# A change to a kernel

A Trainium2 kernel in Tile. Each change is traced through the code before it is run; then its result is given, and at the end why.

## The inputs

From the reference program:

~~~python
D_MODEL = 1024
BATCH = 1
SEQ = 256
DEPTH = 1
MIX_WIDTH = 256
CONV_K = 3
GMLP_GROUPS = 4
GMLP_CHUNK = 128
HEAD_DIM = 64
SB_HEADS = MIX_WIDTH // HEAD_DIM
FOX_HEADS = MIX_WIDTH // HEAD_DIM
Q_BLOCK = 128
N_BRANCH = 4
FFN_HIDDEN = -(-8 * D_MODEL // (3 * 256)) * 256
EPS = 1e-6
IN_SPLIT_SIZES = (MIX_WIDTH, MIX_WIDTH, MIX_WIDTH, 2 * MIX_WIDTH, MIX_WIDTH, MIX_WIDTH, MIX_WIDTH,
                  MIX_WIDTH, MIX_WIDTH, MIX_WIDTH, FOX_HEADS, N_BRANCH * D_MODEL)
N_IN = sum(IN_SPLIT_SIZES)
GRID_W = 64
CTX_LEN = 256
N_HEADS = 8
HEAD_DIM_2 = D_MODEL // 16
QK_W = N_HEADS * 2 * HEAD_DIM_2
V_W = N_HEADS * 2 * HEAD_DIM_2
ATTN_SCALE = HEAD_DIM_2 ** -0.5
ROT_FREQS = HEAD_DIM_2 // 4
ROPE_BASE = 10000.0
LAMBDA_STD = 0.1
F_GROUPS = 4
F_GROUP_DIM = D_MODEL // 8
F_W = F_GROUPS * F_GROUP_DIM
Q_OFF = 0
K_OFF = Q_OFF + QK_W
V_OFF = K_OFF + QK_W
F_OFF = V_OFF + V_W
GA_OFF = F_OFF + F_W
GF_OFF = GA_OFF + D_MODEL
PROJ_W = GF_OFF + D_MODEL
N_GROUPS = 4
def setup_inputs(seed=0):
    out = dict(first_inputs(seed))
    for name, value in second_inputs(seed + 1).items():
        if name != "x":
            out[name + "_2"] = value
    return out
def setup_inputs(seed=0):
    import zlib
    import numpy as np
    out = dict(_drawn_inputs(seed))
    spreads = {}
    factors = {'gmlp_ln_g': 5.027,
     'gmlp_ln_b': 8.0,
     'fox_q_norm_g': 7.164,
     'fox_k_norm_g': 6.886,
     'b_mod_2': 3.91,
     'norm1_g_2': 8.0,
     'norm2_g_2': 7.775,
     'lam_q1_2': 64.0,
     'lam_k1_2': 64.0,
     'lam_q2_2': 6.037,
     'lam_k2_2': 5.57,
     'subln_g_2': 8.0,
     'b_router_group_2': 8.0,
     'b_router_expert_2': 8.0,
     'final_g_2': 8.15}
    for name, (base, spread) in spreads.items():
        noise = np.random.default_rng([zlib.crc32(name.encode()), seed]).standard_normal(out[name].shape)
        drawn = base * np.exp(spread * noise) if base else spread * noise
        out[name] = __import__('jax').numpy.asarray(drawn.astype(out[name].dtype))
    for name, factor in factors.items():
        out[name] = (out[name] * factor).astype(out[name].dtype)
    return out
~~~

## The kernel

This version passes the check below. Parts that the changes do not touch are left out, as marked.

~~~python
import math
from contextlib import ExitStack
import numpy as np
import concourse.bass as bass
import concourse.tile as tile
from concourse import mybir
F32 = mybir.dt.float32
F32R = mybir.dt.float32r
BF = mybir.dt.bfloat16
I32 = mybir.dt.int32
AF = mybir.ActivationFunctionType
OP = mybir.AluOpType
AX = mybir.AxisListType
PSUM = bass.MemoryType.PSUM
EPS = 1e-6
D = 1024
# ... lines 17 to 23 stand in the diff
    parts = []
    parts.append(np.eye(128))
    parts.append((p[None, :] < p[:, None]).astype(np.float64))
    parts.append((p[:, None] <= p[None, :]).astype(np.float64))
    fm = float(np.finfo(np.float32).max)
    parts.append(np.where(p[None, :] <= p[:, None], fm, -fm))
    parts.append(np.broadcast_to(np.arange(CAP)[None, :], (128, CAP)))
    parts.append((p[:, None] < p[None, :]).astype(np.float64))
    ad = 2 * np.pi * ((p[:, None] * p[None, :]) % 128) / 128
    parts.append(np.concatenate([np.cos(ad), np.sin(ad)], 1) / math.sqrt(128))
    n = np.arange(256)
    an = 2 * np.pi * ((n[:, None] * n[None, :]) % 256) / 256
    cn = (np.cos(an) / 16.0).reshape(2, 128, 256).transpose(1, 0, 2).reshape(128, 512)
    sn = (-np.sin(an) / 16.0).reshape(2, 128, 256).transpose(1, 0, 2).reshape(128, 512)
    parts += [cn, sn]
    f32 = np.float32
    inv = (f32(1.0) / (f32(10000.0) ** (np.arange(16, dtype=f32) / f32(16)))).astype(f32)
# ... lines 41 to 46 left out
    parts.append(rp)
# ... lines 48 to 51 left out
def laid_out(v):
# ... lines 53 to 60 left out
    rows = [v[n] for n, _ in ROWS]
    return {"cols": np.ascontiguousarray(np.concatenate(cols, 1)),
            "rows": np.concatenate([np.asarray(r).reshape(-1) for r in rows])}
COLS = {"ident": (0, 128), "norm_mix_g": (128, 8), "norm_ffn_g": (136, 8), "norm1_g_2": (144, 8), "norm2_g_2": (152, 8),
# ... lines 65 to 70 left out
def body(tc, ins, consts, out, dbg=None, cap=CAP):
    nc = tc.nc
    ctx = ExitStack()
    E = ctx.enter_context
    g = {k: v for k, v in ins.items()}
    dbg = dbg or {}
    cst = E(tc.tile_pool(name="cst", bufs=1))
    raw = E(tc.tile_pool(name="raw", bufs=4))
    hl = E(tc.tile_pool(name="hl", bufs=4))
    pa = E(tc.tile_pool(name="pa", bufs=4, space=PSUM))
    px = E(tc.tile_pool(name="px", bufs=4, space=PSUM))
    def f32(ap):
        return ap.bitcast(F32)
    def A4():
        return pa.tile([128, 512], F32, name="acc")
    def X4(parts=128):
        return px.tile([128, 512], F32, name="aux")
# ... lines 88 to 90 left out
    mm = nc.tensor.matmul
# ... lines 92 to 95 left out
    def act(o, i, f=AF.Copy, **k):
        return nc.scalar.activation(o, i, f, **k)
    tt = nc.vector.tensor_tensor
    ts = nc.vector.tensor_scalar
    stt = nc.vector.scalar_tensor_tensor
    def split(src, hi, lo, scale=None):
        if scale is None:
            act(hi, src)
            tt(lo, src, f32(hi), op=OP.subtract)
        else:
            return act(hi, src, scale=scale), stt(lo, src, scale, f32(hi), op0=OP.mult, op1=OP.subtract)
    xt = cst.tile([128, 2, D], F32, name="xt")
    pk = cst.tile([128, COLS["wr"][0]], F32, name="pk")
    ck = cst.tile([128, COFF[C_DD] - 128], F32, name="ck")
    def cc_(i):
        return ck[:, COFF[i] - 128:COFF[i + 1] - 128]
    def pc(nm):
        return pk[:, COLS[nm][0]:COLS[nm][0] + COLS[nm][1]]
    with tc.high_priority(offset=4 * PRIO):
# ... lines 115 to 117 left out
    ident = pc("ident")
# ... lines 119 to 122 left out
    def col(nm, j):
        return pc(nm)[:, j:j + 1]
    mhalf = cst.tile([128, 32], F32, name="mhalf")
    nc.gpsimd.memset(mhalf, -0.5)
    ones = cst.tile([128, 128], F32, name="ones")
# ... lines 128 to 131 left out
    def rms_rstd(src, nm, junk):
        ss = cst.tile([128, 2], F32, name="ss" + nm)
        act(ta(junk, 0), ta(src, 0), AF.Square, accum_out=ss[:, 0:1])
        stt(ta(junk, 1), ta(src, 1), 1.0, ta(src, 1), op0=OP.mult, op1=OP.mult, accum_out=ss[:, 1:2])
        ms = cst.tile([128, 2], F32, name="ms" + nm)
        rs = cst.tile([128, 2], F32, name="rs" + nm)
        for c in ((slice(0, 1), slice(1, 2)) if nm == "m" else (slice(0, 2),)):
            ts(ms[:, c], ss[:, c], 1.0 / D, EPS, op0=OP.mult, op1=OP.add)
            first[0] = rsqrt(rs[:, c], ms[:, c])
        return rs
    def norm_T(src, nm, A, B, hi, lo, T=None, inplace=False):
        own = ExitStack()
        done = []
        if T is None:
            pool = own.enter_context(tc.tile_pool(name="nrm", bufs=1, reuse_waits="tile"))
            def T(name, shape, dt=F32, bufs=2):
                return pool.tile(shape, dt, name=name, bufs=bufs)
        if inplace:
            xn = src
            rs = rms_rstd(src, nm, [T("mw", [128, D]) for _ in range(2)])
        else:
            xn = [T("xn", [128, D]) for _ in range(2)]
            rs = rms_rstd(src, nm, xn)
        for t in range(2):
            ts(xn[t], ta(src, t), rs[:, t:t + 1], None, op0=OP.mult)
        for kt in range(8):
            p = X4()
            for t in range(2):
                nc.tensor.transpose(p[:, t * 128:t * 128 + 128], xn[t][:, kt * 128:kt * 128 + 128], ident)
            if B is None:
                done.append(split(p[:, :256], ka(hi, kt), ka(lo, kt), scale=A(kt)))
            else:
                y = T("yT", [128, 256], bufs=2)
                act(y, p[:, :256], AF.Identity, scale=A(kt), bias=B(kt))
                split(y, ka(hi, kt), ka(lo, kt))
        own.close()
        return done
    ring = [lambda: raw.tile([128, 2048], F32, name="raw")] * 4
    prio = [0]
    after = []
    class W:
        def __init__(self, rv, width):
            a = rv.shape[1]
            self.sa = max(1, 1024 // width)
# ... lines 176 to 185 stand in the diff
                            st.enter_context(tc.issue_after(x.ins))
                    act(h, rv[:, a0:a0 + n])
                    tt(l, rv[:, a0:a0 + n], f32(h), op=OP.subtract)
                self.h.append(h)
                self.l.append(l)
        def __call__(self, k, cs=slice(None)):
            i, r = divmod(k, self.sa)
            return self.h[i][:, r, cs], self.l[i][:, r, cs]
    def fetch(parts, width, r=None):
        a = parts[0][0].shape[1]
        with tc.high_priority(offset=prio[0]):
            if r is None:
                ring.append(ring.pop(0))
                r = ring[-1]()
            rv = r[:, :a * width].rearrange("p (a n) -> p a n", a=a)
            for ap, c0 in parts:
                nc.sync.dma_start(rv[:, :, c0:c0 + ap.shape[2]], ap)
        return rv
    def wload(parts, width, split_=True, rv=None):
        rv = fetch(parts, width) if rv is None else rv
        with tc.high_priority(offset=prio[0]):
            return W(rv, width) if split_ else rv
    def mm3(ps, L, R, start, stop):
        (lh, ll), (rh, rl) = L, R
        mm(ps, lh, rh, start=start, stop=False, skip_group_check=True)
        mm(ps, lh, rl, start=False, stop=False, skip_group_check=True)
        mm(ps, ll, rh, start=False, stop=stop, skip_group_check=True)
    def kview(ap):
        return ap.rearrange("(k p) n -> p k n", p=128)
# ... lines 215 to 220 left out
    def tok_steps(X, view, specs, width, nk=8, cut=None):
        xh, xl = X
        ps = [A4() for _ in range(2)]
        kt = 0
        per = cut or (2048 // width if width in (256, 512, 1024) else 4)
        while kt < nk:
            n = min(per, nk - kt)
            w_ = wload([(view[:, kt:kt + n, c0:c0 + w], o) for c0, w, o in specs], width)
            ks = [(k, t) for k in range(n) for t in range(2)]
            if kt + n == nk:
                ks.sort(key=lambda x: x[1])
            for i, (k, t) in enumerate(ks):
                s = slice(t * 128, t * 128 + 128)
                mm3(ps[t][:, :width], (ka(xh, kt + k)[:, s], ka(xl, kt + k)[:, s]), w_(k),
# ... lines 235 to 240 left out
    def feat_steps(X, view, c0, nk=8):
        xh, xl = X
        ps = [A4() for _ in range(2)]
        for kt in range(0, nk, 4):
            w_ = wload([(view[:, kt:kt + 4, c0:c0 + 512], 0)], 512)
            for k in range(4):
                for j in range(4):
                    js = slice(j * 128, j * 128 + 128)
                    mm3(ps[j // 2][:, (j % 2) * 256:(j % 2) * 256 + 256], w_(k, js),
# ... lines 250 to 264 left out
    ctmp = cst.tile([128, 2, 8], F32, name="ctmp")
    act(ctmp, csil, AF.Tanh, scale=0.5)
    stt(csil, ctmp, 1.0, csil, op0=OP.add, op1=OP.mult)
# ... lines 268 to 271 left out
    def mod_acc(ch, T):
# ... lines 273 to 280 left out
        for kt in range(0, 8, n):
            r = T("mw", [128, n, 512])
            nc.sync.dma_start(r, wm[:, kt:kt + n, ch * 512:ch * 512 + 512])
            for v in range(2 if ch < 4 else 1):
                ac = mods[ch, v]
                for k in range(kt, kt + n):
                    w, c = r[:, k - kt], csil[:, v, k:k + 1]
                    if k == 0:
                        act(ac, w, scale=c)
                    elif v:
                        pr = T("pr", [128, 512])
                        act(pr, w, scale=c)
                        nc.gpsimd.tensor_tensor(ac, ac, pr, op=OP.add)
                    else:
                        stt(ac, w, c, ac, op0=OP.mult, op1=OP.add)
    def mod_fin(ch, T):
        for v in range(2 if ch < 4 else 1):
            ac = mods.pop((ch, v))
# ... lines 299 to 304 left out
            if ch < 4 or 6 <= ch < 10:
                p = X4()
                for j in range(4):
                    nc.tensor.transpose(p[:, j * 128:j * 128 + 128], ac[:, j * 128:j * 128 + 128], ident)
                o = v * 48 + ch * 4
                md = T("md", [128, 4], bufs=2)
                nc.vector.tensor_reduce(md, p.rearrange("p (j k) -> p j k", j=4), axis=AX.X, op=OP.add)
                tt(modc[:, o:o + 4], modc[:, o:o + 4], md, op=OP.add)
    def acol(nm, o, dst):
        stt(dst, modc[:, o:o + 8], 1.0, pc(nm), op0=OP.add, op1=OP.mult)
    A1 = cst.tile([128, 8], F32, name="A1")
    AC = cst.tile([128, 8], F32, name="AC")
    A2c = cst.tile([128, 8], F32, name="A2c")
    def c1(t, j):
        return t[:, j:j + 1]
    xh = cst.tile([128, 8, S], F32R, name="xh")
    xl = cst.tile([128, 8, S], F32R, name="xl")
    X = (xh, xl)
    with tc.high_priority(offset=3 * PRIO):
        done = norm_T(xt, "m", lambda k: col("norm_mix_g", k), None, xh, xl)
    prio[0] = PRIO
# ... lines 326 to 333 stand in the diff
    with tc.issue_after(first[0].ins):
        nc.gpsimd.tensor_copy(trib, cc_(C_TRIS))
        nc.gpsimd.tensor_copy(identb, ident)
        nc.gpsimd.memset(oneb, 1.0)
    wv = kview(g["w_in"][0])
    w2v = kview(g["w_in_2"][0])
    cx_ = E(tc.tile_pool(name="cx", bufs=1))
    ch_ = cx_.tile([128, 8, S], F32R, name="ch")
    cl_ = cx_.tile([128, 8, S], F32R, name="cl")
    with tc.tile_pool(name="mix", bufs=1, reuse_waits="tile") as mx:
        def T(name, shape, dt=F32, bufs=1):
            n = int(np.prod(shape[1:])) * 4
            if 1536 < n <= 2080 and name not in ("ac", "pr"):
                return mx.tile(shape, dt, name=name, tag="m2", bufs=15)
            if name in ("ac", "mw", "ct", "pr"):
                return mx.tile(shape, dt, name=name, bufs=2)
            return mx.tile(shape, dt, name=name, bufs=bufs)
# ... lines 351 to 363 left out
        yT = [(T(f"yh{i}", [128, 2, S], F32R), T(f"yl{i}", [128, 2, S], F32R)) for i in range(4)]
        wcT = T("wcT", [128, 4, 128])
        p = X4()
        for i in range(4):
            nc.tensor.transpose(p[:, i * 128:i * 128 + 128], wsp[:, i], ident)
        tt(wcT, p.rearrange("p (g t) -> p g t", g=4), caus[:, None, :].to_broadcast([128, 4, 128]), op=OP.mult)
        ps = feat_proj(X, wv, 1280)
        sqT = T("sqT", [128, 2, S])
        skT = T("skT", [128, 2, S])
        act(sqT, ps[0].rearrange("p (j t) -> p j t", j=2))
        nc.vector.tensor_copy(skT, ps[1].rearrange("p (j t) -> p j t", j=2))
        ps = tok_proj(X, wv, [(1792, 512, 0)], 512)
# ... lines 376 to 380 left out
        def headsq(p, t, i):
            sq = T("hsq", [128, 256])
            act(sq, p, AF.Square)
            nc.vector.tensor_reduce(ssq[:, i, t], sq.rearrange("p (h d) -> p h d", h=4), axis=AX.X, op=OP.add)
# ... lines 385 to 389 left out
        def sb_scores(h):
            j, b = h // 2, (h % 2) * 64
            z = X4()
            mm(z[:, 0:128], sqT[b:b + 64, j, 0:128], skT[b:b + 64, j, 0:128], start=True, stop=True, skip_group_check=True)
            mm(z[:, 128:384], sqT[b:b + 64, j, 128:256], skT[b:b + 64, j, 0:256], start=False, stop=True, skip_group_check=True)
            be = T("sbw", [128, 384], bufs=2)
            act(be, z[:, :384], AF.Tanh, scale=0.0625)
# ... lines 397 to 409 left out
        def pvT(nm, h):
            w = W_[nm, h]
            p = X4()
            for i in range(3):
                nc.tensor.transpose(p[:, i * 128:i * 128 + 128], w[:, i * 128:i * 128 + 128], ident)
            wt = T("wT", [128, 384], bufs=2)
            act(wt, p[:, :384])
            wTs[nm, h] = wt
        def pv(nm, j, v, y):
            p = X4()
            for e in range(2):
                wt = wTs[nm, 2 * j + e]
                o = e * 256
                vs = slice(j * 128, j * 128 + 128)
                mm(p[:, o:o + 256], v[:, 0, vs], wt[:, 0:256], start=e == 0, stop=False, skip_group_check=True)
                mm(p[:, o + 128:o + 256], v[:, 1, vs], wt[:, 256:384], start=False, stop=True, skip_group_check=True)
            for e in range(2):
                b = e * 64
                split(p[b:b + 64, e * 256:e * 256 + 256], y[0][b:b + 64, j], y[1][b:b + 64, j])
        def four_heads(scores, nm, v, y, step):
# ... lines 430 to 432 left out
            for h in range(4):
                pvT(nm, h)
# ... lines 435 to 437 left out
                if h % 2:
                    pv(nm, h // 2, v, y)
        vv = T("vv", [128, 2, 256])
        fx = T("fx", [128, 2, 4])
        def fill_s():
            ps = yield from tok_steps(X, wv, [(1024, 256, 0), (2816, 4, 256)], 260)
# ... lines 444 to 447 left out
            ps = yield from tok_steps(X, wv, [(2304, 512, 0)], 512)
# ... lines 449 to 455 left out
        def gelu2(x_, o, shape):
            s = T("gs", shape, bufs=2)
# ... lines 458 to 460 left out
            act(s, s, AF.Tanh, scale=math.sqrt(2.0 / math.pi))
            stt(o, s, 1.0, x_, op0=OP.add, op1=OP.mult)
        def fill_f():
            ps = yield from feat_steps(X, wv, 0)
            act(cb, ps[0].rearrange("p (j t) -> p j t", j=2))
            act(cc, ps[1].rearrange("p (j t) -> p j t", j=2))
            ps = yield from feat_steps(X, wv, 512)
            tt(xc[:, :, 2:S + 2], cc, ps[0].rearrange("p (j t) -> p j t", j=2), op=OP.mult)
            gelu2(ps[1].rearrange("p (j t) -> p j t", j=2), u2, [128, 2, 256])
        cb = T("cb", [128, 2, S])
        cc = T("cc", [128, 2, S])
        xc = T("xc", [128, 2, S + 2])
        nc.gpsimd.memset(xc[:, :, 0:2], 0.0)
        u2 = T("u2", [128, 2, S])
# ... lines 475 to 477 left out
        stt(nab, fx, -1.0, fx, op0=OP.mult, op1=OP.min)
# ... lines 479 to 481 left out
        stt(lf, fx, 0.0, nab, op0=OP.min, op1=OP.subtract)
# ... lines 483 to 542 left out
        st = T("st", [128, 2, 8])
# ... lines 544 to 562 left out
        tt(cc, cc, cb, op=OP.mult)
# ... lines 564 to 588 left out
        def branch(n, gts, first):
            wb = g["w_branch"][0, n].rearrange("(k p) m -> p k m", p=128)
            w_ = wload([(wb, 0)], 1024)
            for q in range(4):
# ... lines 593 to 598 left out
                pv_ = p.rearrange("p (e t) -> p e t", e=2)
                gs = gts[q // 2][:, q % 2 * 2:q % 2 * 2 + 2]
# ... lines 601 to 628 left out
    post = E(tc.tile_pool(name="post", bufs=1, reuse_waits="tile"))
    G1, G2 = [post.tile([128, D], F32, name=n) for n in ("G1", "G2")]
    BA = post.tile([128, 2, D], F32, name="BA")
# ... lines 632 to 634 left out
    with hd2 as at:
        def T(name, shape, dt=F32, bufs=1):
            n = int(np.prod(shape[1:])) * 4
            if n > 4096:
                return at.tile(shape, dt, name=name, tag="t8", bufs=1)
            if n > 2048:
                return at.tile(shape, dt, name=name, tag="t4", bufs=8)
            if name[:2] == "vl":
                return at.tile(shape, dt, name=name, tag="vl", bufs=2)
            if n > 1024:
                return at.tile(shape, dt, name=name, tag="t2", bufs=6)
            return at.tile(shape, dt, name=name, bufs=bufs)
# ... lines 647 to 661 left out
        acc = [A4() for _ in range(4)]
        def ffn_in(c):
            gp, up = X4(), X4()
            for kt in range(0, 8, 4):
                w_ = wload([(fi[:, kt:kt + 4, c * 256:c * 256 + 256], 0),
# ... lines 667 to 672 left out
            th = T("th", [128, 512])
# ... lines 674 to 679 left out
        def ffn_out(c, H):
            hh, hlo = H
            w_ = wload([(fo[:, 2 * c:2 * c + 2, :], 0)], 1024)
            for k in range(2):
                for t in range(2):
                    ks = slice(k * 256 + t * 128, k * 256 + t * 128 + 128)
                    for n in range(2):
                        ns = slice(n * 512, n * 512 + 512)
# ... lines 688 to 708 left out
        stt(A2, A2, 1.0, g2b, op0=OP.add, op1=OP.mult)
# ... lines 710 to 735 left out
        def half(ps, w_, k0, feat):
            for k in range(k0, k0 + 4):
                for i in range(2):
                    r = slice(i * 128, i * 128 + 128)
                    if feat:
                        L, R = w_(k, r), (xh[:, k], xl[:, k])
                    else:
                        L, R = (xh[:, k, r], xl[:, k, r]), w_(k)
                    mm3(ps[:, i * 256:i * 256 + 256], L, R, k == 0 and i == 0, k == 7)
        def proj(c0, mid=None, feat=False):
            ps = A4()
            w_ = wload([(w2v[:, :, c0:c0 + 256], 0)], 256)
# ... lines 748 to 778 left out
        hdT = post.tile([128, 8, S], F32, name="hd")
# ... lines 780 to 794 left out
            qk = post.tile([128, 4, 512], F32R, name=("q0", "q1")[c % 2])
# ... lines 796 to 802 left out
            cxt = cx_.tile([128, 4, 512], F32R, name=("ch", "cl")[c % 2])
# ... lines 804 to 811 left out
        def heads(c, step):
            r = QKV[c]
            Q, C = r["Q"], r["C"]
# ... lines 815 to 818 left out
            def maps(n):
                j, t = divmod(n, 2)
                qs = slice(j * 256 + t * 128, j * 256 + t * 128 + 128)
                ks = slice(j * 256, j * 256 + 256)
# ... lines 823 to 828 left out
                st_ = T("sst", [128, 8], bufs=4)
# ... lines 830 to 839 left out
            def turned(n):
# ... lines 841 to 846 left out
                o = slice(t * 128, t * 128 + 128)
                split(p.rearrange("p (k q) -> p k q", k=4), aT[j][0][:, :, o], aT[j][1][:, :, o])
            def attended(j):
                if j == 0:
                    hv.append(A4())
                p = hv[0]
                for k in range(4):
                    v = V[k // 2]
                    cs = slice(k % 2 * 256 + j * 128, k % 2 * 256 + j * 128 + 128)
                    mm3(p[:, j * 256:j * 256 + 256], (v[0][:, cs], v[1][:, cs]), (aT[j][0][:, k], aT[j][1][:, k]), j == 0 and k == 0, k == 3)
            hv = []
            for w in ORDER[c > 0].split():
# ... lines 859 to 870 left out
            for n in range(4):
                mm(p[:, n:n + 1], sq[:, n * 128:n * 128 + 128], ones[:, 0:1], start=n == 0, stop=True, skip_group_check=True)
# ... lines 873 to 880 left out
            for n in range(4):
                mm(p[:, n * 128:n * 128 + 128], hs[:, 8 + n:9 + n].to_broadcast([128, 128]), ident, start=n == 0, stop=True, skip_group_check=True)
            stt(o, o, sg, p, op0=OP.mult, op1=OP.mult)
        def chain(*gs):
            for x in gs:
                yield from x
        fills = [chain(qkv(1), four(0)), chain(qkv(2), four(1)), chain(qkv(3), gates(gf, 4608, 0)), chain(*[gates(gf, 4608, i) for i in range(1, 4)])]
        for _ in qkv(0):
            pass
        for c in range(4):
            heads(c, lambda: next(fills[c], None))
            for _ in fills[c]:
                pass
        fT = fT[0]
        ring += [lambda n=n: cx_.tile([128, 2048], F32R, name=n).bitcast(F32) for n in ("ch", "cl")]
        ring += [lambda n=n: post.tile([128, 2048], F32R, name=n).bitcast(F32) for n in ("q0", "q1")]
        fth = T("fth", [128, 4, S], F32R)
        ftl = T("ftl", [128, 4, S], F32R)
        cn = cb_(C_CN).rearrange("p (k n) -> p k n", k=2)
        sn = cb_(C_SN).rearrange("p (k n) -> p k n", k=2)
        for gg in range(4):
            y12 = T("y12", [128, 2, 256])
            p = X4()
            for t in range(2):
                mm(p[:, t * 256:t * 256 + 256], fT[:, gg, t * 128:t * 128 + 128], cb_(C_DD), start=t == 0, stop=True, skip_group_check=True)
            act(y12, p.rearrange("p (t c) -> p t c", t=2))
            p = X4()
            for k in range(2):
                mm(p[:, 0:256], y12[:, k, 0:128], cn[:, k], start=k == 0, stop=False, skip_group_check=True)
                mm(p[:, 0:256], y12[:, k, 128:256], sn[:, k], start=False, stop=k == 1, skip_group_check=True)
            split(p[:, 0:256], fth[:, gg], ftl[:, gg])
        wa = kview(g["w_attn_out_2"][0])
        wf = kview(g["w_four_out_2"][0])
        for c in range(2):
            ps = feat_proj((fth, ftl), wf, c * 512, nk=4)
            for i in range(2):
                gs = gf[c][:, 2 * i:2 * i + 2]
                stt(gs, gs, 1.0, ps[i].rearrange("p (j t) -> p j t", j=2), op0=OP.add, op1=OP.mult)
        for _ in chain(*[gates(ga, 3584, i) for i in range(4)]):
            pass
        for h in range(8):
            split(hdT[:, h], xh[:, h], xl[:, h])
        ring.append(lambda: post.tile([128, 2048], F32, name="hd"))
        show("attnT", f32(xh))
        show("fourT", f32(fth))
        yh = [T("yh", [128, 4, S], F32R) for _ in range(2)]
        yl = [T("yl", [128, 4, S], F32R) for _ in range(2)]
        for c in range(2):
            ps = feat_proj(X, wa, c * 512)
            for i in range(2):
                s2 = slice(2 * i, 2 * i + 2)
                g1_, g2_ = ga[c][:, s2], gf[c][:, s2]
                stt(g1_, g1_, 1.0, ps[i].rearrange("p (j t) -> p j t", j=2), op0=OP.add, op1=OP.mult)
                tt(g1_, g1_, g2_, op=OP.add)
                split(g1_, yh[c][:, s2], yl[c][:, s2], scale=0.5)
        wo2 = kview(g["w_out_2"][0])
        router_weights()
        xa = [T("xa", [128, D]) for _ in range(2)]
        cuts = (512, 256, 256)
        ss = cst.tile([128, len(cuts), 2], F32, name="ss2")
        pl = X4()
        def residual(c, c0, t, p):
            cs = slice(c0, c0 + cuts[c])
            m_ = T("mo", [128, 512])[:, :cuts[c]]
            tt(m_, p, G1[:, cs], op=OP.mult)
            tt(xt[:, t, cs], xt[:, t, cs], m_, op=OP.add)
            act(m_, xt[:, t, cs], AF.Square, accum_out=ss[:, c, t:t + 1])
        def logits(c, c0, t):
            n = cuts[c]
            p = X4()
            for k in range(n // 128):
                nc.tensor.transpose(p[:, k * 128:k * 128 + 128], xt[:, t, c0 + k * 128:c0 + k * 128 + 128], ident)
            x_ = T("xT", [128, 512])
            act(x_[:, :n], p[:, :n])
            for k in range(n // 128):
                kt = c0 // 128 + k
                mm(pl[:, t * 20:t * 20 + 20], x_[:, k * 128:k * 128 + 128], wr[:, kt], start=kt == 0 and t == 0, stop=kt == 7, skip_group_check=True)
            cs = slice(c0, c0 + n)
            tt(xa[t][:, cs], xt[:, t, cs], A2[:, cs], op=OP.mult)
        c0, late = 0, None
        for c, n in enumerate(cuts):
            last = c == len(cuts) - 1
            ps = tok_proj((yh, yl), wo2, [(c0, n, 0)], n, mid=late, cut=8 if last else 4)
            with tc.high_priority(offset=2 * PRIO if last else 0):
                for t in range(2):
                    residual(c, c0, t, ps[t][:, :n])
                    if last:
# ... lines 968 to 971 left out
        def stay_warm(t, n=256):
            mm(scrap[0:2, 0:n], t, G2[:, 0:n], start=True, stop=True, skip_group_check=True)
        with tc.high_priority(offset=2 * PRIO):
            ms = cst.tile([128, 2], F32, name="ms2")
            rs = cst.tile([128, 2], F32, name="rs2")
            rt = cst.tile([128, 2, 20], F32, name="rt")
            xnh = xh.rearrange("p (t k) s -> p t (k s)", t=2)
            xnl = xl.rearrange("p (t k) s -> p t (k s)", t=2)
            for t in range(2):
                c = slice(t, t + 1)
                nc.vector.tensor_reduce(ms[:, c], ss[:, :, t], axis=AX.X, op=OP.add)
                ts(ms[:, c], ms[:, c], 1.0 / D, EPS, op0=OP.mult, op1=OP.add)
                rsqrt(rs[:, c], ms[:, c])
                stt(rt[:, t], pl[:, t * 20:t * 20 + 20], rs[:, c], brow, op0=OP.mult, op1=OP.add)
                stay_warm(rt[:, t, 0:2])
                stt(xa[t], xa[t], rs[:, c], B2, op0=OP.mult, op1=OP.add)
                stay_warm(xa[t][:, 0:2])
                rounded = act(xnh[:, t], xa[t])
                tt(xnl[:, t], xa[t], f32(xnh[:, t]), op=OP.subtract)
                stay_warm(f32(xnl[:, t, 0:2]))
    show("x1", xt)
    NE, EH = 16, 512
    with tc.tile_pool(name="moe", bufs=1, reuse_waits="tile") as mo:
        def T(name, shape, dt=F32, bufs=1, tag=""):
            return mo.tile(shape, dt, name=name, bufs=bufs, tag=tag)
# ... lines 997 to 1002 stand in the diff
        def first_max(l, n, nm, op, out=None):
            m = T(nm + "m", [128, 2])
            nc.vector.reduce_max(m, l, axis=AX.X)
            stay_warm(m)
            c = T(nm + "c", [128, 2, n])
            for t in range(2):
                stt(c[:, t], l[:, t], m[:, t:t + 1], kio[:, 0:n], op0=OP.is_equal, op1=OP.mult)
            ix = T(nm + "i", [128, 2])
            nc.vector.reduce_max(ix, c, axis=AX.X)
            if nm != "r2":
                stay_warm(ix)
            tt(c, c, ix[:, :, None].to_broadcast([128, 2, n]), op=op)
            return m, c
        mg_, N = first_max(lg, 4, "rg", OP.is_lt)
        lem = T("lem", [128, 2, 4, 4])
        stt(lem, N[:, :, :, None].to_broadcast([128, 2, 4, 4]), -1e30, le.rearrange("p t (g e) -> p t g e", g=4), op0=OP.mult, op1=OP.add)
# ... lines 1019 to 1022 left out
        nc.vector.reduce_sum(wg, eg, axis=AX.X)
# ... lines 1024 to 1026 left out
        stt(lemf, O1, -3e30, lemf, op0=OP.mult, op1=OP.add)
        m2, O2 = first_max(lemf, 16, "r2", OP.is_equal)
        selb = T("selb", [128, 2, 16], BF)
        tt(selb, O1, O2, op=OP.add)
        sel = T("sel", [128, 2, 16])
        tt(sel, O1, O2, op=OP.add)
# ... lines 1033 to 1035 left out
        act(T("sw", [128, 2]), w12[:, 0], AF.Silu)
# ... lines 1037 to 1040 left out
        gate = cst.tile([128, 2, 16], F32, name="gate")
        tt(gate, O1, w12[:, 1][:, :, None].to_broadcast([128, 2, 16]), op=OP.mult)
        tt(O2, O2, w12[:, 2][:, :, None].to_broadcast([128, 2, 16]), op=OP.mult)
        tt(gate, gate, O2, op=OP.add)
        show("gate", gate)
        g3 = T("g3", [128, 2, 16, 3], BF)
        gr = T("gr", [128, 2, 16])
        nc.vector.tensor_copy(g3[:, :, :, 0], gate)
        tt(gr, gate, g3[:, :, :, 0], op=OP.subtract)
        nc.vector.tensor_copy(g3[:, :, :, 1], gr)
        tt(gr, gr, g3[:, :, :, 1], op=OP.subtract)
        nc.vector.tensor_copy(g3[:, :, :, 2], gr)
        p = X4()
        mm(p[:, 0:16], trib, selb[:, 0], start=True, stop=True, skip_group_check=True)
        mm(p[:, 16:32], oneb, selb[:, 0], start=False, stop=False, skip_group_check=True)
        mm(p[:, 16:32], trib, selb[:, 1], start=False, stop=True, skip_group_check=True)
        mm(p[:, 32:48], oneb, selb[:, 0], start=False, stop=False, skip_group_check=True)
        mm(p[:, 32:48], oneb, selb[:, 1], start=False, stop=True, skip_group_check=True)
        rk = cst.tile([128, 2, 16], F32, name="rk")
        stt(rk, p[:, 0:32].rearrange("p (t e) -> p t e", t=2), 1.0, sel, op0=OP.add, op1=OP.mult)
        ts(rk, rk, -1.0, None, op0=OP.add)
        cnt = T("cnt", [128, 1])
        nc.vector.reduce_max(cnt, p[:, 32:48], axis=AX.X)
        cnti = cst.tile([128, 1], I32, name="cnti")
        nc.vector.tensor_copy(cnti, cnt)
        if cap < CAP:
            ov = T("ov", [128, 2, 16])
            ts(ov, rk, float(cap), 1000.0, op0=OP.is_ge, op1=OP.mult)
            tt(rk, rk, ov, op=OP.add)
# ... lines 1070 to 1208 stand in the diff
        def rstd(t):
            for n, x_, o, _ in halves(t):
                act(o, x_, AF.Square, accum_out=fs[:, t, n:n + 1])
            tt(fs[:, t, 2:3], fs[:, t, 0:1], fs[:, t, 1:2], op=OP.add)
            ts(fs[:, t, 2:3], fs[:, t, 2:3], 1.0 / D, EPS, op0=OP.mult, op1=OP.add)
            rsqrt(fs[:, t, 3:4], fs[:, t, 2:3])
        def normed():
            r0, r1 = fs[:, 0, 3:4], fs[:, 1, 3:4]
            for n, x_, o, f_ in halves(0):
                stt(o, x_, r0, f_, op0=OP.mult, op1=OP.mult)
            (_, xa_, oa, fa), (_, xb, ob, fb) = halves(1)
            tt(ob, xb, fb, op=OP.mult)
            act(ob, ob, scale=r1)
            stt(oa, xa_, r1, fa, op0=OP.mult, op1=OP.mult)
        for t in range(2):
            for n in range(2):
                cs = slice(n * 512, n * 512 + 512)
                tt(xt[:, t, cs], xt[:, t, cs], acc[2 * t + n], op=OP.add)
            rstd(t)
        normed()
        cv = nc.values_load(cnti[0:1, 0:1], min_val=0, max_val=256)
        with tc.If(cv > cap):
# ... lines 1231 to 1238 stand in the diff
                p = X4()
                for t in range(2):
                    nc.tensor.transpose(p[:, t * 128:t * 128 + 128], xf[:, t, kt * 128:kt * 128 + 128], ident)
                act(yT_[:, kt], p[:, :256])
            for e in range(NE):
                w1 = kview(g["w_exp_gate_2"][0, e])
                w3 = kview(g["w_exp_up_2"][0, e])
                w2 = kview(g["w_exp_down_2"][0, e])
                GU = []
                for w in (w1, w3):
                    ps = [A4(), A4()]
                    for kt in range(0, 8, 4):
                        wt = wload([(w[:, kt:kt + 4], 0)], 512, split_=False)
                        for k in range(4):
                            for j in range(4):
# ... lines 1254 to 1260 stand in the diff
                    stt(hv, hv, 1.0, GU[0][i], op0=OP.add, op1=OP.mult)
                    stt(hv, hv, 0.5, GU[1][i], op0=OP.mult, op1=OP.mult)
                Y = [X4() for _ in range(4)]
                for kt in range(0, 4, 2):
                    wt = wload([(w2[:, kt:kt + 2], 0)], 1024, split_=False)
                    for k in range(2):
                        for t in range(2):
                            for n in range(2):
                                mm(Y[2 * t + n], hd_[:, kt + k, t * 128:t * 128 + 128], wt[:, k, n * 512:n * 512 + 512],
                                   start=kt + k == 0, stop=kt + k == 3, skip_group_check=True)
                for t in range(2):
                    for n in range(2):
                        cs = slice(n * 512, n * 512 + 512)
                        m_ = T("mo3", [128, 512], bufs=2, tag="yeh")
                        stt(m_, Y[2 * t + n], go[:, t, e:e + 1], G2[:, cs], op0=OP.mult, op1=OP.mult)
                        tt(xt[:, t, cs], xt[:, t, cs], m_, op=OP.add)
            for t in range(2):
                rstd(t)
            normed()
        for t in range(2):
            for n in (range(2) if t == 0 else (1, 0)):
                cs = slice(n * 512, n * 512 + 512)
                (nc.sync, nc.scalar)[n].dma_start(out[0, t * 128:t * 128 + 128, cs], oo[:, t, cs])
    ctx.close()
_INS = ["x", "norm_mix_g", "w_in", "w_conv", "w_spatial", "b_spatial", "gmlp_ln_g", "gmlp_ln_b", "fox_q_norm_g",
# ... lines 1286 to 1288 left out
        "w_router_expert_2", "b_router_expert_2", "w_exp_gate_2", "w_exp_up_2", "w_exp_down_2", "final_g_2"]
def kernel(**inputs):
# ... lines 1291 to 1303 left out
    out = nc.dram_tensor("out_0_dram", (1, S, D), F32, kind="ExternalOutput").ap()
# ... lines 1305 to 1308 left out
~~~

## The check

Each version is built for the chip and then run in the instruction-level simulator with its race detector on. The run must end, and the outputs must be finite and agree with the reference within bounds. A version can fail by a data race, a semaphore race, a deadlock, NaN or inf, wrong values, a read of memory that it has not written, or a refusal by the build. The simulator fills memory that was never written with NaN and refuses most reads of bytes that still belong to an earlier tile. Tile gives a tile its slot at its first write; tiles of one tag take their slots in the order in which the code first writes them, while other ready work may be reordered; a deadlock over slots is found when the kernel is built.

## Change 1, to the kernel above

~~~diff
--- before.py
+++ after.py
@@ -17,7 +17,6 @@
 S = 256
 CAP = 64
 PRIO = 1200
-NSPLIT = {}
 C_IDENT, C_STRICT, C_CAUS, C_MIN, C_IOTA, C_TRIS, C_DD, C_CN, C_SN, C_ROPE = range(10)
 def host_consts():
     p = np.arange(128)
@@ -176,10 +175,9 @@
             self.h, self.l = [], []
             for i, a0 in enumerate(range(0, a, self.sa)):
                 n = min(self.sa, a - a0)
-                h = hl.tile([128, 1024], F32R, name="wh")
-                l = hl.tile([128, 1024], F32R, name="wl")
-                h = h[:, :n * width].rearrange("p (a n) -> p a n", a=n)
-                l = l[:, :n * width].rearrange("p (a n) -> p a n", a=n)
+                w = hl.tile([128, 2048], F32R, name="w")
+                h = w[:, :n * width].rearrange("p (a n) -> p a n", a=n)
+                l = w[:, 1024:1024 + n * width].rearrange("p (a n) -> p a n", a=n)
                 with ExitStack() as st:
                     if after:
                         for x in after.pop(0):
@@ -326,8 +324,6 @@
     after += [done[0],done[0],done[3]]
     with tc.high_priority(offset=PRIO):
         nc.sync.dma_start(ck, consts[:, 128:COFF[C_DD]])
-    twice = cst.tile([128, CAP], F32, name="twice")
-    tt(twice, ident[:, 0:CAP], ident[:, CAP:128], op=OP.add)
     kio = cst.tile([128, 16], F32, name="kio")
     ts(kio, cc_(C_IOTA)[:, 0:16], -1.0, 32.0, op0=OP.mult, op1=OP.add)
     trib, oneb, identb = [cst.tile([128, 128], BF, name=n) for n in ("trib", "oneb", "identb")]
@@ -997,6 +993,7 @@
         urgent = tc.high_priority(offset=2 * PRIO)
         urgent.__enter__()
         ring.append(lambda: post.tile([128, 2048], F32, name="BA"))
+        ring.extend([lambda: hl.tile([128, 2048], F32R, name="w").bitcast(F32)] * 4)
         show("rt", rt)
         lg, le = rt[:, :, 0:4], rt[:, :, 4:20]
         iota = cc_(C_IOTA)
@@ -1070,139 +1067,122 @@
         urgent.__exit__(None, None, None)
         def gather(q):
             es = slice(4 * q, 4 * q + 4)
-            slb = T("slb", [128, 2, 4, 2, CAP], BF)
+            slb = T("slb", [128, 2, 4, CAP], BF)
             sl = T("sl", [128, 2, 4, CAP], F32R)
             def places(o, t):
                 return tt(o, iota[:, None, :].to_broadcast([128, 4, CAP]), rk[:, t, es][:, :, None].to_broadcast([128, 4, CAP]), op=OP.is_equal)
             if q == 0:
-                chosen = [places(sl[:, t], t) for t in range(2)]
-            for t in range(2):
-                for a in range(2):
-                    placed = places(slb[:, t, :, a], t)
+                for t in range(2):
+                    places(sl[:, t], t)
+            for t in range(2):
+                places(slb[:, t], t)
                 if q:
-                    act(sl[:, t], slb[:, t, :, 0])
-                    chosen = [placed]
-            xg = [T("xg", [128, 8, 2, 2, CAP], F32R, bufs=3) for _ in range(2)]
-            for kt in range(8):
+                    act(sl[:, t], slb[:, t])
+            xg = T("xg", [128, 8, 4 * CAP], bufs=2)
+            for kt in range(0, 8, 2):
                 p = X4()
-                for a, part in enumerate((xnh, xnl)):
-                    for t in range(2):
-                        mm(p[:, a * 256:a * 256 + 256], part[:, t, kt * 128:kt * 128 + 128], sl[:, t].rearrange("p e s -> p (e s)"),
-                           start=a == 0 and t == 0, stop=t == 1, skip_group_check=True)
-                pv_ = p.rearrange("p (a f e s) -> p f e a s", a=2, f=2, e=2)
-                copied = act(xg[0][:, kt], pv_[:, 0])
-                copied = copied, (nc.vector.tensor_copy if q and kt % 2 else act)(xg[1][:, kt], pv_[:, 1])
-            return [xg, None, None, copied, chosen + [placed], slb]
+                for k in range(2):
+                    ks = slice((kt + k) * 128, (kt + k) * 128 + 128)
+                    for i, (part, t) in enumerate(((xnh, 0), (xnh, 1), (xnl, 0), (xnl, 1))):
+                        mm(p[:, k * 256:k * 256 + 256], part[:, t, ks], sl[:, t].rearrange("p e s -> p (e s)"),
+                           start=k == 0 and i == 0, stop=i == 3, skip_group_check=True)
+                (nc.vector.tensor_copy if kt % 4 else act)(xg[:, kt:kt + 2], p.rearrange("p (k c) -> p k c", k=2))
+            return xg, slb
         def back(q, slb):
-            st_ = T("slT", [128, 4, S], F32R, bufs=2)
-            for e in range(0, 4, 2):
-                p = px.tile([128, 512], BF, name="aux")
-                for f in range(2):
-                    for t in range(2):
-                        o = f * 256 + t * 128
-                        nc.tensor.transpose(p[:, o:o + 128], slb[:, t, e + f].rearrange("p a s -> p (a s)"), identb)
-                act(st_[:, e:e + 2], p.rearrange("p (f t) -> p f t", f=2))
+            st_ = T("slT", [128, 2, S], F32R, bufs=2)
+            p = px.tile([128, 512], BF, name="aux")
+            for f in range(2):
+                for t in range(2):
+                    o = f * 256 + t * 128
+                    nc.tensor.transpose(p[:, o:o + 128], slb[:, t, 2 * f:2 * f + 2].rearrange("p e s -> p (e s)"), identb)
+            act(st_, p.rearrange("p (f t) -> p f t", f=2))
             p = X4()
-            for e in range(4):
+            for f in range(2):
+                e = 4 * q + 2 * f
                 for t in range(2):
-                    mm(p[:, 3 * e:3 * e + 3], slb[:, t, e].rearrange("p a s -> p (a s)"), g3[:, t, 4 * q + e], start=e == 0 and t == 0, stop=t == 1, skip_group_check=True)
-            gsl = T("gsl", [128, 4], bufs=2)
-            nc.vector.reduce_sum(gsl, p[:, 0:12].rearrange("p (e c) -> p e c", c=3), axis=AX.X)
+                    mm(p[:, 6 * f:6 * f + 6], slb[:, t, 2 * f:2 * f + 2].rearrange("p e s -> p (e s)"),
+                       g3[:, t, e:e + 2].rearrange("p e c -> p (e c)"), start=f == 0 and t == 0, stop=t == 1, skip_group_check=True)
+            gsl = T("gsl", [128, 2], bufs=2)
+            pv_ = p[:, 0:12].rearrange("p (f e c) -> p f e c", f=2, e=2)
+            for e in range(2):
+                b = slice(64 * e, 64 * e + 64)
+                nc.vector.reduce_sum(gsl[b], pv_[b, :, e], axis=AX.X)
             return st_, gsl
-        def gate_up(e, Q, after=None):
+        def gate_up(i, xg):
             GU = []
-            for i, nm in enumerate(("w_exp_gate_2", "w_exp_up_2")):
-                w = kview(g[nm][0, e])
+            for nm in ("w_exp_gate_2", "w_exp_up_2"):
                 p = X4()
+                GU.append(p)
                 for kt in range(0, 8, 4):
-                    with ExitStack() as st:
-                        for x in after[2 * i + kt // 4] if after else ():
-                            st.enter_context(tc.issue_after(x.ins))
-                        w_ = wload([(w[:, kt:kt + 4], 0)], 512, rv=early.pop((e, i, kt), None))
-                    for k in range(4):
-                        L = Q[0][e % 4 // 2][:, kt + k, e % 2].rearrange("p a s -> p (a s)")
-                        wh, wl = w_(k)
-                        mm(p, L, wh, start=kt + k == 0, stop=False)
-                        mm(p, L, wl, start=False, stop=kt + k == 7)
-                if i == 0:
-                    s_ = T("gus", [128, 512])
-                    act(s_[0:64], p[64:128])
-                    act(s_[64:128], p[0:64])
-                    tt(s_, s_, p, op=OP.add)
-                    act(s_, s_, AF.Silu)
+                    ws = [wload([(kview(g[nm][0, 2 * i + e])[:, kt:kt + 4], 0)], 512, split_=False) for e in range(2)]
+                    for k in range(kt, kt + 4):
+                        for e in range(2):
+                            c = (i % 2 * 2 + e) * CAP
+                            mm(p[64 * e:64 * e + 64], xg[:, k, c:c + CAP], ws[e][:, k - kt], start=k == 0, stop=k == 7, skip_group_check=True)
+                if len(GU) == 1:
+                    s_ = T("gus", [128, 512], bufs=2)
+                    act(s_, p, AF.Silu)
             th = T("eth", [128, 512], bufs=2)
             tt(th, s_, p, op=OP.mult)
             return th
-        def down(e, th, Q):
-            w2 = kview(g["w_exp_down_2"][0, e])
+        def down(i, th, way):
+            st_, gsl = way
             p = X4()
             for k in range(4):
-                mm(p[:, k * 64:k * 64 + 64], th[:, k * 128:k * 128 + 128], twice, start=k == 0, stop=True, skip_group_check=True)
-            ns_ = NSPLIT.get(e, 1)
-            hT = []
-            for i in range(ns_):
-                hT.append(T("hT", [128, 2, 2, CAP], F32R, bufs=3))
-                split(p[:, i * 128:i * 128 + 128].rearrange("p (k s) -> p k s", k=2), hT[i][:, :, 0], hT[i][:, :, 1])
-            hN = [None] * 2
-            for i in range(ns_, 2):
-                hN[i] = T("hN", [128, 2, CAP], bufs=3)
-                act(hN[i], p[:, i * 128:i * 128 + 128].rearrange("p (k s) -> p k s", k=2))
+                nc.tensor.transpose(p[:, k * 128:k * 128 + 128], th[:, k * 128:k * 128 + 128], ident)
+            hT = T("hT", [128, 4, 2, CAP], bufs=2)
+            act(hT, p.rearrange("p (k e s) -> p k e s", k=4, e=2))
             Y = [X4(), X4()]
-            R = slice(0, 128 if ns_ else 64)
-            ws = [wload([(w2[:, 2 * i:2 * i + 2], 0)], 1024, split_=i < ns_) for i in range(2)]
-            kn = [(k, n) for k in (0, 2, 3, 1) for n in range(2)]
-            if e == NE - 1:
-                kn.sort(key=lambda x: x[1])
-            for k, n in kn:
-                ns = slice(n * 512, n * 512 + 512)
-                i, k2 = divmod(k, 2)
-                if i < ns_:
-                    L = hT[i][:, k2].rearrange("p a s -> p (a s)")
-                    wh, wl = ws[i](k2, ns)
-                    mm(Y[n], L, wh, start=k == 0, stop=False, skip_group_check=True)
-                    mm(Y[n], L, wl, start=False, stop=k == 1, skip_group_check=True)
-                else:
-                    mm(Y[n][:64], hN[i][:, k2], ws[i][:, k2, ns], start=k == 0, stop=k == 1, skip_group_check=True)
+            last = i == NP - 1
+            w2 = [kview(g["w_exp_down_2"][0, 2 * i + e]) for e in range(2)]
+            for k0 in range(0, 4, 2):
+                ws = [wload([(w2[e][:, k0:k0 + 2], 0)], 1024, split_=False) for e in range(2)]
+                kn = [(k, n) for k in range(k0, k0 + 2) for n in range(2)]
+                if last and k0:
+                    kn.sort(key=lambda x: x[1])
+                for k, n in kn:
+                    for e in range(2):
+                        mm(Y[n][64 * e:64 * e + 64], hT[:, k, e], ws[e][:, k - k0, n * 512:n * 512 + 512], start=k == 0, stop=k == 3, skip_group_check=True)
+            gs = gsl[:, i % 2:i % 2 + 1]
             for n in range(2):
                 yh_ = T("yeh", [128, 512], F32R, bufs=2)
                 yl_ = T("yel", [128, 512], F32R, bufs=2)
-                gs = Q[2][R, e % 4:e % 4 + 1]
-                if e < NE - 1:
-                    split(Y[n][R], yh_[R], yl_[R], scale=gs)
+                if not last:
+                    split(Y[n], yh_, yl_, scale=gs)
                 else:
                     yg = T("yg", [128, 512], bufs=2, tag="eth")
-                    stt(yg[R], Y[n][R], gs, G2[R, n * 512:n * 512 + 512], op0=OP.mult, op1=OP.mult)
-                    split(yg[R], yh_[R], yl_[R])
+                    stt(yg, Y[n], gs, G2[:, n * 512:n * 512 + 512], op0=OP.mult, op1=OP.mult)
+                    split(yg, yh_, yl_)
                 for t in range(2):
-                    L = Q[1][R, e % 4, t * 128:t * 128 + 128]
-                    mm(acc[2 * t + n], L, yh_[R], start=e in (0, NE - 1), stop=False)
-                    mm(acc[2 * t + n], L, yl_[R], start=False, stop=e >= NE - 2)
-        KEY = (1, 1, 4)
-        early = {KEY: fetch([(kview(g[("w_exp_gate_2", "w_exp_up_2")[KEY[1]]][0, KEY[0]])[:, KEY[2]:KEY[2] + 4], 0)], 512,
-                            T("early", [128, 2048], bufs=3, tag="xg"))}
-        Qs = {0: gather(0)}
-        th = gate_up(0, Qs[0], ((), (Qs[0][4][1], rounded), (Qs[0][4][2], Qs[0][3][1]), (Qs[0][4][2], Qs[0][3][1])))
-        Qs[0][1:3] = back(0, Qs[0][5])
+                    L = st_[:, i % 2, t * 128:t * 128 + 128]
+                    mm(acc[2 * t + n], L, yh_, start=i in (0, NP - 1), stop=False)
+                    mm(acc[2 * t + n], L, yl_, start=False, stop=i >= NP - 2)
+        NP = NE // 2
+        ring.append(lambda: T("xr8", [128, 2048]))
+        xgs, slots = {}, {}
+        xgs[0], slots[0] = gather(0)
+        th = gate_up(0, xgs[0])
+        ways = {0: back(0, slots[0])}
         acc = [A4() for _ in range(4)]
-        for e in range(NE):
-            if e % 4 == 2 and e + 2 < NE:
-                with tc.issue_after(Qs[e // 4][3][1].ins):
-                    Q = Qs[e // 4 + 1] = gather(e // 4 + 1)
-                    Q[1:3] = back(e // 4 + 1, Q[5])
-            th2 = gate_up(e + 1, Qs[(e + 1) // 4]) if e + 1 < NE else None
-            if e == NE - 1:
+        for i in range(NP):
+            if i % 2 == 0 and i + 2 < NP:
+                q = i // 2 + 1
+                xgs[q], slots[q] = gather(q)
+                ways[q] = back(q, slots[q])
+            th2 = gate_up(i + 1, xgs[(i + 1) // 2]) if i + 1 < NP else None
+            if i == NP - 1:
                 for t in range(2):
                     for n in range(2):
                         cs = slice(n * 512, n * 512 + 512)
-                        m_ = T("mo2", [128, 512], tag="gus")
+                        m_ = T("mo2", [128, 512], bufs=2, tag="gus")
                         tt(m_, acc[2 * t + n], G2[:, cs], op=OP.mult)
                         tt(xt[:, t, cs], xt[:, t, cs], m_, op=OP.add)
                 acc = [A4() for _ in range(4)]
-            down(e, th, Qs[e // 4])
+            down(i, th, ways[i // 2])
             th = th2
         fg = post.tile([128, D], F32, name="G1")
         nc.sync.dma_start(fg, bc_rows(g["final_g_2"], D))
-        oo = T("oo", [128, 2, D], bufs=3, tag="xg")
+        oo = T("oo", [128, 2, D], bufs=2, tag="xg")
         fs = cst.tile([128, 2, 4], F32, name="fs")
         def halves(t):
             return [(n, xt[:, t, n * 512:n * 512 + 512], oo[:, t, n * 512:n * 512 + 512], fg[:, n * 512:n * 512 + 512]) for n in range(2)]
@@ -1231,8 +1211,8 @@
             go = T("go", [128, 2, 16])
             ts(go, rk, float(cap), None, op0=OP.is_ge)
             tt(go, go, gate, op=OP.mult)
-            xf = T("xf", [128, 2, D], bufs=3, tag="xg")
-            yT_ = T("yTo", [128, 8, S], bufs=3, tag="xg")
+            xf = T("xf", [128, 2, D], bufs=2, tag="xg")
+            yT_ = T("yTo", [128, 8, S], tag="xr8")
             for t in range(2):
                 tt(xf[:, t], f32(xnh[:, t]), f32(xnl[:, t]), op=OP.add)
             for kt in range(8):
@@ -1254,7 +1234,7 @@
                                 mm(ps[j // 2][:, (j % 2) * 256:(j % 2) * 256 + 256], wt[:, k, j * 128:j * 128 + 128], yT_[:, kt + k],
                                    start=kt + k == 0 and j % 2 == 0, stop=kt + k == 7, skip_group_check=True)
                     GU.append(ps)
-                hd_ = T("hdo", [128, 4, S], bufs=2, tag="slT")
+                hd_ = T("hdo", [128, 4, S])
                 for i in range(2):
                     hv = hd_[:, 2 * i:2 * i + 2].rearrange("p a t -> p (a t)")
                     act(hv, GU[0][i], AF.Tanh, scale=0.5)
~~~

### Trace

1. The diff, hunk by hunk.
- `NSPLIT` is removed.
- `W.__init__`: tags `wh` and `wl` (4 slots of 4096 B each) become one tag `w` (4 slots of 8192 B), with halves at columns 0 and 1024.
- `twice` is removed (256 B of `cst`).
- The MoE head appends four ring entries that allocate `hl` tag `w`, bitcast to F32.
- `gather`: `slb` halves, `xg` becomes one F32 tile of `[128, 8, 256]` with `bufs=2`.
- `back`: `slT` is `[128, 2, S]`, `gsl` is `[128, 2]`.
- `gate_up` and `down` process expert pairs, in partition halves 0-63 and 64-127.
- The main loop runs 8 pairs. A ring entry `T("xr8", [128, 2048])` is added and `early` goes.
- `oo` and `xf` take tag `xg` with `bufs=2`. In the `If`, `yT_` moves to tag `xr8`. `hdo` gets its own tag.

2. `W` halves. A width of 512 gives `sa=2`, so h covers columns 0..1023 and l covers 1024..2047. A width of 260 gives `sa=3`, so l covers 1024..1803. A width of 1024 gives `sa=1` and l ends at 2048. No overlap arises. The two writers touch disjoint halves, and `f32(h)` is read after `act(h, ...)` through a tracked dependency. This closes.

3. Removed names. `NSPLIT`, `twice`, `early`, `chosen`, `placed` and `copied` have no remaining use in the new text. `rounded` is still assigned and simply unused. The `issue_after` edges that go with them only ordered issue; the data dependencies come from tile tracking. Nothing is lost for correctness.

4. `gather`, q=0. `places(sl[:, t], t)` writes both t. For q=1..3, `slb` is written and then `act(sl[:, t], slb[:, t])` copies it. Per bank, k=0 issues four matmuls into columns 0-255, with start only at i=0. k=1 writes columns 256-511 with start false. Are those bits clear? The Trainium skill's PSUM page says that the first matmul's flag clears the whole 2 KiB bank on the written quadrants, so the first write of columns 256-511 overwrites and the other three add. All 512 columns are copied to `xg[:, kt:kt+2]`, for kt = 0, 2, 4, 6. Closed.

5. `gate_up`, i=0: `c` is 0 and 64. i=1: 128 and 192. i=7: `xgs[3]`, 128 and 192. Output `p[64*e:64*e+64]` starts at partition 0 or 64, a legal column tile. Does the e=1 start at k=0 clear e=0's bits? M=64 covers quadrants 2 and 3 only, and e=0 owns quadrants 0 and 1, so each half keeps its sum. Both operands are fp32. `xg` holds the sum of the high and low parts times a 0/1 selection, so no scale is missing.

6. `back`. The transpose of `slb[:, t, 2f:2f+2]` puts expert 2f on partitions 0-63 and 2f+1 on 64-127, matching `gate_up`. The gate product has 6 columns per f, viewed as `f e c`. `pv_[b, :, e]` on partitions 64e..64e+63 picks e's own three columns and reduces to `gsl[b]` of shape `[64, 2]`. `gs = gsl[:, i%2]` is the right pair. Both halves of `gsl` are written.

7. `down`. Transposing `th` yields, per k, 128 hidden rows by (e, slot). `hT[:, k, e]` is 128 by 64. Y accumulates k=0..3 with start at k=0 and stop at k=3, per half and per bank. With `last` and k0=2 the order becomes n-major, and k=3 is still last for each n. Then K=128 over slots of both experts against `st_[:, i%2]` sums the pair into `acc`. Start at i in (0, 7) suits `acc` being reallocated at i=7; stop at i>=6 is consistent. Values hold.

8. Slots in the main loop. `eth` holds `th` of pair i and i+1 in 2 slots. At i=7, `yg` first takes pair 6's slot; the second waits for pair 7's transposes, which precede it. `xg`: q=2 is written at i=2 after q=0's last reader (pair 1, traced at i=0). q=3 at i=4 follows q=1's last reader, pair 3, traced at i=2. `slT` with 2 slots holds ways q and q+1; ways 2, written at i=2, needs ways 0, last read in `down(1)`, which precedes. No cycle.

9. Space. `xg` 24576 to 16384, `xr8` +8192, `slT` 8192 to 4096, `hdo` +4096, `gus` +2048, `hT`/`hN` 4608 to 4096, `slb` -1024, `twice` -256. The net is about +256 B. The full total cannot be formed from the printed lines.

10. Ring in the MoE. `fetch` does `ring.append(ring.pop(0)); r = ring[-1]()`, so every entry is taken in rotation. The entries are 4 `raw`, `ch`, `cl`, `q0`, `q1`, `hd`, `BA`, 4 `w` and `xr8`: 15. No printed line removes one. In the main loop an `xr8` weight tile is read by its matmuls and released before the next turn; 8 pairs times 8 loads is 64 fetches. That works with a single slot.

11. Ring in the overflow block. `yT_ = T("yTo", [128, 8, S], tag="xr8")` has default `bufs=1`, the same slot as the ring's `T("xr8", ...)`. With an empty `tag`, the tile shares by its name, as `tag="gus"` for `mo2` with `T("gus")` shows, so both use tag `xr8`, one slot. Does a weight fetch ask for that slot while `yT_` lives? Each expert issues 2+2+2 `wload(..., split_=False)` calls, 96 in all. Within any 15 successive fetches the `xr8` entry comes up once, so it comes up by expert 2 at the latest. At that point `yT_` is still read by `mm(ps[j // 2]..., wt[...], yT_[:, kt + k])` for every later expert through e=15.

12. Can the scheduler slip past it? The weight DMA into the new `xr8` tile needs the release of `yT_`, which depends on all its accessors, the matmuls of e=15 among them. Those write `A4()` tiles of 4 `acc` slots handed out in first-write order, so they come after the accumulators of experts 2..14. The early expert cannot be finished without the stalled weight tile, whether it is a gate/up or a down weight, and the `hd_` and `Y` slots also chain the experts. The wait closes on itself. The runtime condition `cv > cap` does not matter: the block is traced and slots are allocated at build.

13. In the old text `yT_` had tag `xg`, which no ring entry used. `xf` and `oo` on `xg` with 2 slots are safe: `oo` replaces q=2 and `xf` replaces q=3, both finished.

14. Weighing. The arithmetic, banks and operands of the paired path hold. The only fault is the slot cycle between `yT_` and the ring's `xr8` tile; it is independent of the data and of the schedule, and would be met when the kernel is built. The forecast is a deadlock over slots.

Verdict before the run: it deadlocks (chance of passing: 6 in 100).

### Result

The version deadlocked.

~~~text
DeadlockException: Deadlock detected!
Tile xr8_9466 (needed by I-9467, InstDMACopy from kernel.py::200) is waiting for a slot of tag 'xr8' (without tag= or offset=, a tile's tag is its name) of pool 'moe' (bufs=1); all of that tag's slots are held by yTo_9272.
Tile q0_9785 (needed by I-9786, InstDMACopy from kernel.py::200) is waiting for a slot of tag 'q0' (without tag= or offset=, a tile's tag is its name) of pool 'post' (bufs=1); all of that tag's slots are held by q0_9484.
Tile q1_9803 (needed by I-9804, InstDMACopy from kernel.py::200) is waiting for a slot of tag 'q1' (without tag= or offset=, a tile's tag is its name) of pool 'post' (bufs=1); all of that tag's slots are held by q1_9513.
Tile raw_9823 (needed by I-9824, InstDMACopy from kernel.py::200) is waiting for a slot of tag 'raw' (without tag= or offset=, a tile's tag is its name) of pool 'raw' (bufs=4); all of that tag's slots are held by raw_9523, raw_9547, raw_9565, raw_9585.
Tile ch_9904 (needed by I-9905, InstDMACopy from kernel.py::200) is waiting for a slot of tag 'ch' (without tag= or offset=, a tile's tag is its name) of pool 'cx' (bufs=1); all of that tag's slots are held by ch_9603.
Tile cl_9922 (needed by I-9923, InstDMACopy from kernel.py::200) is waiting for a slot of tag 'cl' (without tag= or offset=, a tile's tag is its name) of pool 'cx' (bufs=1); all of that tag's slots are held by cl_9632.
Tile hd_9942 (needed by I-9943, InstDMACopy from kernel.py::200) is waiting for a slot of tag 'hd' (without tag= or offset=, a tile's tag is its name) of pool 'post' (bufs=1); all of that tag's slots are held by hd_9642.
Tile BA_9960 (needed by I-9961, InstDMACopy from kernel.py::200) is waiting for a slot of tag 'BA' (without tag= or offset=, a tile's tag is its name) of pool 'post' (bufs=1); all of that tag's slots are held by BA_9666.
[cut]
~~~

## Trying a fix

Steps 11 and 12 already found it. The message's first line is their cycle: `xr8_9466`, needed by I-9467, waits for the one slot held by `yTo_9272`; the other printed ring waits follow, and the list is cut. The ring must lose its `xr8` entry before `yT_` lives.

~~~diff
--- before.py
+++ after.py
@@ -1159,5 +1159,6 @@
                     mm(acc[2 * t + n], L, yl_, start=False, stop=i >= NP - 2)
         NP = NE // 2
-        ring.append(lambda: T("xr8", [128, 2048]))
+        xr8 = lambda: T("xr8", [128, 2048])
+        ring.append(xr8)
         xgs, slots = {}, {}
         xgs[0], slots[0] = gather(0)
@@ -1213,4 +1214,5 @@
             tt(go, go, gate, op=OP.mult)
             xf = T("xf", [128, 2, D], bufs=2, tag="xg")
+            ring.remove(xr8)
             yT_ = T("yTo", [128, 8, S], tag="xr8")
             for t in range(2):
~~~

The overflow block then fetches from 14 entries, none of which shares a slot with `yT_`, so its last reader at e=15 blocks no weight load. The pair loop keeps all 15, and its last `xr8` tile is released by its matmuls before `yT_` is written. No pool grows. The remaining risk is a fault hidden behind the build's refusal, in space or in the pair path's values; the trace found none, which outweighs it. Chance of passing: 87 in 100.

The patched version passed the check.

The pass confirms that dropping the ring's `xr8` entry ends the deadlock; it does not show that the overflow branch was taken, and the patched version was not run on a chip. The patch cures the fault and gives up one weight buffer in that block, 14 entries in place of 15. "The ring must lose its `xr8` entry" is too strong: a separate tag for `yT_` would also break the cycle, if space allowed.

## Why change 1 failed

A tile may not hold a slot that a later fetch needs while the tile's own last use waits, directly or through other tiles, for that fetch. Here `yT_` holds the only slot of tag `xr8`. The sharing comes from `tag="xr8"` on `yT_` together with the new `ring.append` line. Before the change `yT_` had tag `xg`, which no ring entry used, so its long life blocked no weight load.

On a chip. The build stops while the instructions are being ordered, so no program exists and nothing reaches a chip.

The trace in hindsight. The forecast was right, by the real cause. Steps 10 to 12 decided it, but step 10 is false in its count: "8 pairs times 8 loads is 64 fetches". `gate_up` makes 8 loads and `down` makes 4, so it is 12 per pair and 96 fetches. The conclusion is unaffected. Step 11's bound, expert 2 at the latest, holds: counted from the first fetch of the pair loop, `xr8` comes up at every fifteenth fetch, up to 90 in that loop and next at 105, which is the ninth of the block and expert 1's third. Step 9's total rested on left-out lines, and the patched version, which adds no space, passed the build. That pass also bears out the paired path in steps 4 to 8 as far as the check goes.

To carry over. When a change adds a source to a rotation of buffers, check every later tile given the tag of that source. If such a tile stays live across fetches that still draw on the rotation, count the turns until the source comes up again, and see whether the tile's last use waits for that fetch.
